# A change to a kernel

A Trainium2 kernel in Tile for eight cores. Each change is traced through the code before it is run; then its result is given, and at the end why.

## The inputs

From the reference program:

~~~python
D_MODEL = 1024
BATCH = 1
SEQ = 256
DEPTH = 1
HEAD_DIM = 64
NSA_KV_GROUPS = 2
NSA_HEADS = (D_MODEL // 2) // HEAD_DIM
NSA_HPG = NSA_HEADS // NSA_KV_GROUPS
NSA_WIDTH = NSA_HEADS * HEAD_DIM
NSA_BRANCHES = 3
CMP_BLOCK = 32
CMP_STRIDE = 16
CMP_HIDDEN = 256
SEL_BLOCK = 64
SEL_TOPN = 16
WINDOW = 512
DIFF_QK_DIM = 64
DIFF_V_DIM = 2 * DIFF_QK_DIM
DIFF_HEADS = (D_MODEL - NSA_WIDTH) // DIFF_V_DIM
DIFF_WIDTH = DIFF_HEADS * DIFF_V_DIM
MIX_WIDTH = NSA_WIDTH + DIFF_WIDTH
N_ATTN_HEADS = NSA_HEADS + DIFF_HEADS
OFF_NSA_KV = NSA_WIDTH
OFF_NSA_GATE = OFF_NSA_KV + NSA_BRANCHES * 2 * NSA_KV_GROUPS * HEAD_DIM
OFF_DIFF_Q = OFF_NSA_GATE + NSA_HEADS * NSA_BRANCHES
OFF_DIFF_K = OFF_DIFF_Q + DIFF_HEADS * 2 * DIFF_QK_DIM
OFF_DIFF_V = OFF_DIFF_K + DIFF_HEADS * 2 * DIFF_QK_DIM
IN_COLS = OFF_DIFF_V + DIFF_WIDTH
REL_BUCKETS = 32
REL_MAX_DIST = 128
PEER_HEADS = 8
PEER_NKEYS = 128
PEER_EXPERTS = PEER_NKEYS ** 2
PEER_TOPK = 16
PEER_QDIM = 256
QBLOCK = 128
def setup_float32(seed: int = 0) -> dict:
    key = jax.random.key(0)
    ks = jax.random.split(key, 22)
    f32 = jnp.float32
    L, D = DEPTH, D_MODEL
    def nrm(k, shape, sd):
        return sd * jax.random.normal(k, shape, f32)
    return {
        'x': nrm(ks[0], (BATCH, SEQ, D), 1.0),
        'c': nrm(ks[1], (BATCH, D), 1.0),
        'rel_bias': nrm(ks[2], (REL_BUCKETS, N_ATTN_HEADS), 0.5),
        'ada_w': nrm(ks[3], (L, D, 6 * D), 0.5 * D ** -0.5),
        'ada_b': nrm(ks[4], (L, 6 * D), 0.02),
        'norm1_g': 1.0 + nrm(ks[5], (L, D), 0.02),
        'norm2_g': 1.0 + nrm(ks[6], (L, D), 0.02),
        'w_in': nrm(ks[7], (L, D, IN_COLS), D ** -0.5),
        'w_out': nrm(ks[8], (L, MIX_WIDTH, D), MIX_WIDTH ** -0.5),
        'cmp_pos': nrm(ks[9], (L, 2, CMP_BLOCK, HEAD_DIM), 0.02),
        'cmp_w1': nrm(ks[10], (L, 2, CMP_BLOCK * HEAD_DIM, CMP_HIDDEN), (CMP_BLOCK * HEAD_DIM) ** -0.5),
        'cmp_w2': nrm(ks[11], (L, 2, CMP_HIDDEN, HEAD_DIM), CMP_HIDDEN ** -0.5),
        'lam_q1': nrm(ks[12], (L, DIFF_QK_DIM), 0.1),
        'lam_k1': nrm(ks[13], (L, DIFF_QK_DIM), 0.1),
        'lam_q2': nrm(ks[14], (L, DIFF_QK_DIM), 0.1),
        'lam_k2': nrm(ks[15], (L, DIFF_QK_DIM), 0.1),
        'diff_subln_g': 1.0 + nrm(ks[16], (L, DIFF_V_DIM), 0.02),
        'peer_wq': nrm(ks[17], (L, D, PEER_HEADS * PEER_QDIM), D ** -0.5),
        'peer_sub_keys': nrm(ks[18], (L, 2, PEER_NKEYS, PEER_QDIM // 2), (PEER_QDIM // 2) ** -0.5),
        'peer_u': nrm(ks[19], (L, PEER_EXPERTS, D), D ** -0.5),
        'peer_v': nrm(ks[20], (L, PEER_EXPERTS, D), 1.0),
        'final_g': 1.0 + nrm(ks[21], (D,), 0.02),
    }
def setup_float32(seed=0):
    import zlib
    import numpy as np
    out = dict(_drawn_inputs(seed))
    spreads = {}
    factors = {'norm1_g': 4.566,
     'cmp_pos': 22.009,
     'lam_q1': 2.972,
     'lam_q2': 21.916,
     'diff_subln_g': 19.554,
     'final_g': 7.544,
     'norm2_g': 3.745}
    for name, (base, spread) in spreads.items():
        noise = np.random.default_rng([zlib.crc32(name.encode()), seed]).standard_normal(out[name].shape)
        drawn = base * np.exp(spread * noise) if base else spread * noise
        out[name] = __import__('jax').numpy.asarray(drawn.astype(out[name].dtype))
    for name, factor in factors.items():
        out[name] = (out[name] * factor).astype(out[name].dtype)
    return out
def setup_inputs():
    return {k: jnp.asarray(v).astype(jnp.bfloat16) for k, v in setup_float32(0).items()}
~~~

## The kernel

This version passes the check below. Parts that the changes do not touch are left out, as marked.

~~~python
import math
import ml_dtypes
import numpy as np
import concourse.bass as bass
from concourse import mybir
A = mybir.AluOpType
F = mybir.ActivationFunctionType
X = mybir.AxisListType.X
BF = mybir.dt.bfloat16
F32 = mybir.dt.float32
I32 = mybir.dt.int32
CORES = ("core_a", "core_b", "hbm")
NEG = -1e30
def input_shard_spec():
    return {
        "c": (None, CORES),
        "ada_w": (None, CORES, None),
        "peer_u": (None, CORES, None),
        "peer_v": (None, CORES, None),
    }
def _consts():
    c = np.zeros((128, 128 * 4 + 2 + 512), np.float32)
# ... lines 23 to 35 left out
def _codes():
    t = [(a << 4) | b for a in range(2) for b in range(16)]
    t += [(a << 4) | b for a in (2, 3) for b in range(5)]
    t += [(a << 4) | b for a in range(4, 16) for b in range(3)]
    row = np.concatenate([np.arange(128), np.arange(128), np.array(t)]).astype(np.int32)
    return np.broadcast_to(row, (128, row.size)).copy()
LAM_INIT = 0.8 - 0.6 * math.exp(-0.3 * 0)
def kernel(tc, ins, outs):
    with tc.manual_schedule():
        _body(tc, ins, outs[0])
def _body(tc, ins, out):
    nc = tc.nc
    V, S, G, T, SY = nc.vector, nc.scalar, nc.gpsimd, nc.tensor, nc.sync
    mm = T.matmul
    cst = nc.inline_tensor(_consts(), name="cst")
    cstu = nc.inline_tensor(_codes(), name="cstu")
    gate = nc.dram_tensor("gate", [16, 1], F32)
    gateb = nc.dram_tensor("gateb", [16, 1], BF)
    dd = nc.dram_tensor("dtoep", [12, 512], BF)
    with tc.sbuf_pool(name="sb", bufs=1) as sb, tc.psum_pool(name="pa", bufs=4) as pa, tc.psum_pool(
        name="pb", bufs=2
    ) as pb, tc.psum_pool(name="pt", bufs=2) as ptp, tc.sbuf_pool(name="unp", bufs=2) as unp:
        def st(shape, dt, name, tag=None):
            return sb.tile(shape, dt, name=name, tag=tag or name)
        def PA(shape=(128, 512), dt=F32):
            return pa.tile(list(shape), dt, name="pa")
        def PB(shape=(128, 512), dt=F32):
            return pb.tile(list(shape), dt, name="pb")
        def PT(shape=(128, 1024), dt=BF):
            return ptp.tile(list(shape), dt, name="pt")
        cs = st([128, 514 + 512], BF, "cs")
        ccol = st([128, 1], BF, "ccol")
        xn = st([128, 2, 1024], BF, "xn", "xn")
# ... lines 69 to 71 left out
        S.dma_start(out=cs[:, 0:514], in_=cst[:, 0:514])
        SY.dma_start(out=ccol[:], in_=ins["c"].rearrange("o p -> p o"))
        xv = ins["x"].rearrange("o (j p) d -> p (o j) d", p=128)
        SY.dma_start(out=xn[:, 0], in_=xv[:, 0])
        SY.dma_start(out=ada1[:], in_=ins["ada_w"][0, :, 0:2048])
        SY.dma_start(out=xn[:, 1], in_=xv[:, 1])
        S.preload_act_table_set("natural_log_exp_and_others")
        S.dma_start(out=relx[0:32, :], in_=ins["rel_bias"][:, :])
        S.dma_start(out=cs[:, 514:1026], in_=cst[:, 514:1026])
        pid = SY.partition_id()
        pidG = G.partition_id()
        pidS = S.partition_id()
        ident, anti, iota, ones, vld, Eoh = (
            cs[:, 0:128], cs[:, 128:256], cs[:, 256:384], cs[:, 384:512], cs[:, 512:513], cs[:, 514:1026],
        )
        vrow = st([73, 128], BF, "vrow")
        G.dma_start(out=vrow[0:48, :], in_=ins["ada_b"].rearrange("o (k p) -> (o k) p", p=128))
        G.dma_start(out=vrow[48:56, :], in_=ins["norm1_g"].rearrange("o (k p) -> (o k) p", p=128))
        G.dma_start(out=vrow[56:64, :], in_=ins["norm2_g"].rearrange("o (k p) -> (o k) p", p=128))
        G.dma_start(out=vrow[64:72, :], in_=ins["final_g"].rearrange("(k p) -> k p", p=128))
        G.dma_start(out=vrow[72:73, :], in_=ins["diff_subln_g"][:, :])
        W = ins["w_in"].rearrange("o (k p) n -> p (o k) n", p=128)
        wa = st([128, 8, 963], BF, "wa", "wa")
        g64 = (pid // 4) * 64
        d128 = (pid // 2) * 128
        par = pid % 2
        def load_w(dst, n, src):
            SY.dma_start(out=wa[:, :, dst : dst + n], in_=W[:, :, bass.ds(src, n)])
        w1 = st([128, 16, 64], BF, "w1")
        posr = st([16, 128], BF, "posr")
        ada2 = st([128, 4096], BF, "ada2")
        w2 = st([64, 2, 4, 64], BF, "w2")
        xo = st([32, 1024], BF, "xo")
        woN = st([128, 4, 1024], BF, "woN")
        woD = st([128, 4, 1024], BF, "woD")
        wq = st([128, 8, 256], BF, "wq")
        skr = st([128, 2, 128], BF, "skr")
        codes = st([128, 256 + 78], I32, "codes")
        vv = st([128, 16, 1024], BF, "vv")
        U = ins["peer_u"].rearrange("o (n p) d -> p (o n) d", p=128)
        Vd = ins["peer_v"].rearrange("o (n p) d -> p (o n) d", p=128)
        ngate = iter(range(16))
        def hold(ap):
            i = next(ngate)
            SY.dma_start(out=(gate if ap.dtype == F32 else gateb)[i : i + 1, :], in_=ap)
        mod1 = st([128, 8, 16], F32, "mod1")
        mod2 = st([128, 8, 32], F32, "mod2")
# ... lines 119 to 121 left out
        H = st([128, 8, 8, 32], BF, "H")
        RT = [st([128, 3, 16], BF, f"RT{j}") for j in range(2)]
        GR = [st([128, 8, 256], BF, f"GR{j}") for j in range(2)]
        rR = [st([128, 8, 128], BF, f"rR{j}") for j in range(2)]
        fin = [st([128, 8, 128], BF, f"fin{j}") for j in range(2)]
        allb = [mod1, mod2, hidA, rN, rD, H, *RT, *GR, *rR, *fin]
        with tc.collective(replica_groups=[list(range(8))], shared_outs=[b[:] for b in allb], sems=len(allb)) as cc:
            sem = iter(cc.sems)
            def xchg(dst, src, **kw):
                s = next(sem)
                n = cc.remote_dma_broadcast_einops(dst, src, remote_sem=s, **kw)
                cc.wait_inc(s, n, acquire=[dst])
# ... lines 134 to 147 left out
            junk = st([128, 128], BF, "junk")
            hT = st([128, 8, 256], BF, "hT")
            rstd1 = st([128, 2], F32, "rstd1")
            XP = [PA() for _ in range(4)]
            def rsqrt(dst, src, tmp, scale):
                S.activation(tmp, src, F.Ln, scale=scale, bias=epst[:, 0:1])
                S.activation(dst, tmp, F.Exp, scale=-0.5)
            def xp(k):
                return XP[k // 2][:, (k % 2) * 256 : (k % 2) * 256 + 256]
            def x_half(j):
                S.activation(hT[:, 4 * j : 4 * j + 4].rearrange("p a b -> p (a b)"), xn[:, j], F.Square, accum_out=ss[:, j : j + 1])
                rsqrt(rstd1[:, j : j + 1], ss[:, j : j + 1], ss[:, j : j + 1], 1.0 / 1024)
                dhi = st([128, 128], BF, f"dhi{j}")
                dlo = st([128, 128], BF, f"dlo{j}")
                V.tensor_scalar_mul(dhi[:], ident, rstd1[:, j : j + 1])
                V.scalar_tensor_tensor(out=dlo[:], in0=ident, scalar=rstd1[:, j : j + 1], in1=dhi[:], op0=A.mult, op1=A.subtract)
                return dhi, dlo
            def x_mm(j, d, ks=range(8)):
                for k in ks:
                    for i in range(2):
                        mm(xp(k)[:, j * 128 : (j + 1) * 128], lhsT=xn[:, j, k * 128 : (k + 1) * 128], rhs=d[i][:], start=(i == 0), stop=(i == 1))
            wt = ptp.tile([128, 512], F32, name="pt")
            def warm(n):
                for _ in range(n):
                    mm(wt[:], lhsT=ident, rhs=cs[:, 0:512], start=True, stop=True)
            d0 = x_half(0)
            x_mm(0, d0, range(4))
            pm = PB()
            for n in range(16):
                mm(pm[:, 2 * n : 2 * n + 2], lhsT=ada1[:, n * 128 : (n + 1) * 128], rhs=sil[:], start=True, stop=True)
            pd = PB()
            mm(pd[0:12, :], lhsT=relx[:], rhs=Eoh[0:33, :], start=True, stop=True)
            dsb = st([12, 512], BF, "dsb")
            S.copy(dsb[:], pd[0:12, :])
            m1s = st([128, 16], F32, "m1s")
            V.reduce_sum(m1s[:], pm[:, 0:32].rearrange("p (j h) -> p j h", h=2), axis=X)
            xchg(mod1[:], m1s[:], repeat="R p f -> S p R f")
            G.dma_start(out=dd[:, :], in_=dsb[:])
            bN = st([128, 256], BF, "bN")
            base = dd[bass.ds(pidG, 1), 0:16]
            G.dma_start(out=bN[:], in_=bass.AP(dd, base.offset, [[1, 128], [1, 256]]))
            bD = st([128, 256], BF, "bD")
            base = dd[bass.ds(pidG // 2 + 8, 1), bass.ds((1 - pidG % 2) * 16, 16)]
            G.dma_start(out=bD[:], in_=bass.AP(dd, base.offset, [[32, 8], [1, 16], [1, 256]]))
            lamq = st([128, 4, 64], BF, "lamq")
            for i, n in enumerate(("lam_q1", "lam_k1", "lam_q2", "lam_k2")):
# ... lines 194 to 208 left out
            hold(m1s[0:1, 0:1])
            SY.dma_start(out=posr[:], in_=ins["cmp_pos"].rearrange("o v (a b) d -> (o v) a (b d)", b=2)[bass.ds(par, 1)].rearrange("v a f -> (v a) f"))
            load_w(128, 64, 768 + g64)
            load_w(192, 64, 1024 + g64)
            SY.dma_start(
                out=w1[:],
                in_=ins["cmp_w1"].rearrange("o v (a p) h -> p (o v) a h", p=128)[:, bass.ds(par, 1), :, bass.ds((pid // 2) * 64, 64)].rearrange("p v a h -> p (v a) h"),
            )
            load_w(256, 64, pid * 64)
# ... lines 218 to 222 left out
            load_w(448, 128, 2328 + d128)
            SY.dma_start(out=w2[:, 0], in_=ins["cmp_w2"][0, 0].rearrange("(q p) n -> p q n", p=64))
            SY.dma_start(out=w2[:, 1], in_=ins["cmp_w2"][0, 1].rearrange("(q p) n -> p q n", p=64))
            shA = st([128, 8], F32, "shA")
            a1 = st([128, 8], F32, "a1")
# ... lines 228 to 231 left out
            V.tensor_add(shA[:], m1r[:, 0:8], bT[:, 0:8])
            hL = st([128, 8, 256], BF, "hL")
            xf = st([128, 8, 256], F32, "xf", "woD")
            for k in range(8):
                if k % 2 == 0:
                    V.tensor_scalar(out=hT[:, k], in0=xp(k), scalar1=a1[:, k : k + 1], scalar2=shA[:, k : k + 1], op0=A.mult, op1=A.add)
                else:
                    S.activation(hT[:, k], xp(k), F.Identity, scale=a1[:, k : k + 1], bias=shA[:, k : k + 1])
            def xf_(*ks):
                for k in ks:
                    S.activation(xf[:, k], xp(k), F.Identity, scale=a1[:, k : k + 1], bias=shA[:, k : k + 1])
                    if k % 2 == 0:
                        G.tensor_tensor(out=hL[:, k], in0=xf[:, k], in1=hT[:, k], op=A.subtract)
            xf_(0, 1)
            def proj(c0, n=128, lo=False, pool=PA):
                p = pool()
                for k in range(8):
                    mm(p[0:n, 0:256], lhsT=wa[:, k, c0 : c0 + n], rhs=hT[:, k], start=(k == 0), stop=(k == 7 and not lo))
                for k in (0, 2, 4, 6, 1, 3, 5, 7) if lo else ():
                    mm(p[0:n, 0:256], lhsT=wa[:, k, c0 : c0 + n], rhs=hL[:, k], start=False, stop=(k == 7))
                return p
            tok = st([128, 2, 256], BF, "tok")
            p = proj(0, pool=PB)
            S.copy(tok[0:64, 0, :], p[0:64, 0:256])
            V.tensor_copy(tok[64:128, 0, 0:255], p[0:64, 1:256])
            S.copy(tok[0:64, 1, :], p[64:128, 0:256])
            V.tensor_copy(tok[64:128, 1, 0:255], p[64:128, 1:256])
            xf_(2)
            p = proj(128, pool=PB)
            kT = st([128, 256], BF, "kT")
            S.copy(kT[:], p[:, 0:256])
            pp_ = PT()
            T.transpose(pp_[:, 0:16], posr[:], ident[0:16, 0:16])
            posT = st([128, 16], BF, "posT")
            V.tensor_copy(posT[:], pp_[:, 0:16])
            ph = PB()
            for a in range(16):
                mm(ph[0:64, 0:30], lhsT=w1[:, a], rhs=tok[:, :, 2 * a : 2 * a + 225 : 16], start=(a == 0), stop=(a == 15))
            for a in range(16):
                mm(ph[0:64, 32:33], lhsT=w1[:, a], rhs=posT[:, a : a + 1], start=(a == 0), stop=(a == 15))
            p = proj(256, 64, pool=PB)
            qT = st([128, 256], BF, "qT")
            pb_ = st([64, 1], F32, "pb_")
# ... lines 275 to 281 left out
            V.tensor_scalar_max(hu[:], hu[:], -50.0)
            S.activation(hu[:], hu[:], F.Exp, scale=-2.0 * math.sqrt(2.0 / math.pi))
            V.tensor_scalar_add(hu[:], hu[:], 1.0)
            V.reciprocal(hu[:], hu[:])
            hid = st([64, 30], BF, "hid")
            V.tensor_mul(hid[:], hu[:], hx[:])
            xchg(hidA[:], hid[:], repeat="R p f -> S p R f")
            S.mul(qT[0:64, :], p[0:64, 0:256], 0.125)
            V.tensor_scalar_mul(qT[64:128, :], p[0:64, 0:256], 0.125)
            xf_(3, 4, 5, 6, 7)
            for k in (1, 3, 5, 7):
                V.tensor_sub(hL[:, k], xf[:, k], hT[:, k])
            hold(hu[0:1, 0:1])
            SY.dma_start(out=ada2[:], in_=ins["ada_w"][0, :, 2048:6144])
            SY.dma_start(out=xo[:], in_=ins["x"][0, bass.ds(pid * 32, 32), :])
            SY.dma_start(out=woN[:], in_=ins["w_out"][0, 0:512].rearrange("(h p) n -> p h n", p=128))
            SY.dma_start(out=woD[:], in_=ins["w_out"][0, 512:1024].rearrange("(h p) n -> p h n", p=128))
            un0 = st([128, 2, 1024], BF, "un0", "xn")
            SY.dma_start(out=un0[:], in_=U[:, 0:2])
            un1 = unp.tile([128, 2, 1024], BF, name="un")
            SY.dma_start(out=un1[:], in_=U[:, 2:4])
            def maxes(segs, name):
                nm = st([128, len(segs)], F32, name + "m")
                for i, (ap, w) in enumerate(segs):
                    V.tensor_reduce(out=nm[:, i : i + 1], in_=ap, axis=X, op=A.max, negate=True)
                return nm
            def exps(segs, nm, name):
                sm = st([128, len(segs)], F32, name + "s")
                P = []
                for i, (ap, w) in enumerate(segs):
                    pt = st([128, w], BF, f"{name}p{i}")
                    S.activation(pt[:], ap, F.Exp, bias=nm[:, i : i + 1], accum_out=sm[:, i : i + 1])
                    P.append(pt)
                V.reciprocal(sm[:], sm[:])
                return P, sm
            def diag(scal, name):
                d = st([128, 128], BF, name)
                V.tensor_scalar_mul(d[:], ident, scal)
                return d
            def nsa_logits(j):
                w = 128 * (j + 1)
                L = [PA(), PA()]
                for b in range(2):
                    mm(L[b][:, 0:w], lhsT=anti, rhs=bN[:, 128 - 128 * j : 256], start=True, stop=False)
                    mm(L[b][:, 0:w], lhsT=qT[b * 64 : (b + 1) * 64, j * 128 : (j + 1) * 128], rhs=kT[b * 64 : (b + 1) * 64, 0:w], start=False, stop=True)
                return [(L[b][:, 0:w], w) for b in range(2)]
            pN = PB()
            def nsa_coef(j, sm):
                c = st([128, 2], F32, f"cf{j}")
                V.tensor_mul(c[:], sm[:], gt[:, j, 1:3])
                return [diag(c[:, i : i + 1], f"dn{j}{i}") for i in range(2)]
            def nsa_pt(j, P, dgn):
                pp = PA()
                for b in range(2):
                    for s in range(j + 1):
                        c = b * (j + 1) + s
                        mm(pp[:, c * 128 : (c + 1) * 128], lhsT=P[b][:, s * 128 : (s + 1) * 128], rhs=dgn[b][:], start=True, stop=True)
                pT_ = st([128, 256 * (j + 1)], BF, f"pT{j}")
                S.copy(pT_[:], pp[:, 0 : 256 * (j + 1)])
                return pT_
            def nsa_o(j, pT_):
                for b in range(2):
                    for s in range(j + 1):
                        c = b * (j + 1) + s
                        mm(pN[:, j * 128 : (j + 1) * 128], lhsT=vn[:, s, b * 128 : (b + 1) * 128], rhs=pT_[:, c * 128 : (c + 1) * 128], start=(c == 0), stop=False)
            s1 = nsa_logits(1)
            m1 = maxes(s1, "n1")
            s0 = nsa_logits(0)
            P1, sm1 = exps(s1, m1, "n1")
            m0 = maxes(s0, "n0")
            P0, sm0 = exps(s0, m0, "n0")
            p = proj(579, 128, True)
            dkT = st([128, 256], F32, "dkT")
            V.tensor_copy(dkT[:], p[:, 0:256])
            p = proj(707, 128, True)
            dqT = st([128, 8, 16], F32, "dqT")
            S.mul(
                dqT[:].unsqueeze(2),
                p[:, 0:256].rearrange("p (s q i) -> p s q i", s=8, q=2)[:, :, bass.ds(pidS % 2, 1), :],
                0.125,
            )
            lp = st([128, 2, 64], F32, "lp")
            V.tensor_mul(lp[:], lamq[:, 0::2, :], lamq[:, 1::2, :])
            ls = st([128, 2], F32, "ls")
            V.reduce_sum(ls[:], lp[:], axis=X)
            S.activation(ls[:], ls[:], F.Exp)
            nlam = st([128, 1], F32, "nlam")
            V.tensor_sub(nlam[:], ls[:, 1:2], ls[:, 0:1])
            V.tensor_scalar_add(nlam[:], nlam[:], -LAM_INIT)
            LD = [PA(), PA()]
            for m in range(2):
                mm(LD[m][:, 0:256], lhsT=anti, rhs=bD[:], start=True, stop=False)
                mm(LD[m][:, 0:256], lhsT=dqT[m * 64 : (m + 1) * 64].rearrange("p s i -> p (s i)"), rhs=dkT[m * 64 : (m + 1) * 64, :], start=False, stop=True)
            vn = st([128, 2, 384], BF, "vn")
            gt = st([128, 2, 3], F32, "gt")
            for j in range(2):
                p = PA()
                for k in range(8):
                    mm(p[:, 0:259], lhsT=hT[:, k, j * 128 : (j + 1) * 128], rhs=wa[:, k, 320:579], start=(k == 0), stop=(k == 7))
                V.tensor_scalar_max(gt[:, j], p[:, 256:259], -80.0)
                V.tensor_copy(
                    vn[:, j, 0:256].rearrange("p (b u d) -> p b u d", b=2, u=2),
                    p[:, 0:128].rearrange("p (b d) -> p b d", b=2).unsqueeze(2).to_broadcast([128, 2, 2, 64]),
                )
                S.copy(vn[:, j, 256:384], p[:, 128:256])
            S.activation(gt[:], gt[:], F.Exp, scale=-1.0)
            V.tensor_scalar_add(gt[:], gt[:], 1.0)
            V.reciprocal(gt[:], gt[:])
            V.tensor_mul(gt[:, 0, 0:1], gt[:, 0, 0:1], vld)
            dg1 = nsa_coef(1, sm1)
            dg0 = nsa_coef(0, sm0)
            sd = [(LD[m][:, 0:256], 256) for m in range(2)]
            md_ = maxes(sd, "dif")
            PD, smd = exps(sd, md_, "dif")
            V.tensor_mul(smd[:, 1:2], smd[:, 1:2], nlam[:])
            dg = [diag(smd[:, m : m + 1], f"dg{m}") for m in range(2)]
            pT1 = nsa_pt(1, P1, dg1)
            pT0 = nsa_pt(0, P0, dg0)
            pk = PB()
            for q in range(4):
                mm(pk[0:64, 0:30], lhsT=w2[:, 0, q], rhs=hidA[:, 2 * q, :], start=(q == 0), stop=(q == 3))
# ... lines 403 to 405 left out
            kc = st([64, 15], BF, "kc")
            S.copy(kc[:], pk[0:64, bass.ds((pidS // 4) * 15, 15)])
            vc = st([15, 128], BF, "vc")
            for u in range(2):
                S.copy(vc[:, u * 64 : (u + 1) * 64], pk[0:15, bass.ds((pidS // 4) * 64 + 64, 64)])
            pq = PA()
            for s in range(2):
                for m in range(2):
                    mm(pq[:, s * 128 : (s + 1) * 128], lhsT=PD[m][:, s * 128 : (s + 1) * 128], rhs=dg[m][:], start=(m == 0), stop=(m == 1))
            Lc = PA()
            for j in range(2):
                nb = 7 + 8 * j
                mm(Lc[:, j * 16 : j * 16 + nb], lhsT=anti, rhs=bN[:, 159 - 128 * j : 256 : 16], start=True, stop=False)
                mm(Lc[:, j * 16 : j * 16 + nb], lhsT=qT[0:64, j * 128 : (j + 1) * 128], rhs=kc[:, 0:nb], start=False, stop=True)
            pdT = st([128, 256], BF, "pdT")
            V.tensor_copy(pdT[:], pq[:, 0:256])
# ... lines 422 to 426 left out
            nsa_o(1, pT1)
            po = PA()
            for s in range(2):
                mm(po[:, 0:128], lhsT=pdT[:, s * 128 : (s + 1) * 128], rhs=vn[:, s, 256:384], start=(s == 0), stop=(s == 1))
# ... lines 431 to 434 left out
            V.tensor_copy(od[:], po[:, 0:128])
            pc_ = PB()
            for j in range(2):
                nb = 7 + 8 * j
                mm(pc_[0:nb, j * 128 : (j + 1) * 128], lhsT=Pc[j][:, 0:nb], rhs=dgc[j][:], start=True, stop=True)
            pTc = st([15, 256], BF, "pTc")
            V.tensor_copy(pTc[0:7, 0:128], pc_[0:7, 0:128])
            V.tensor_copy(pTc[:, 128:256], pc_[0:15, 128:256])
            mm(pN[:, 128:256], lhsT=vc[:, :], rhs=pTc[:, 128:256], start=False, stop=True)
            nsa_o(0, pT0)
            mm(pN[:, 0:128], lhsT=vc[0:7, :], rhs=pTc[0:7, 0:128], start=False, stop=True)
            sN = st([128, 8, 32], BF, "sN")
            S.copy(sN[:].rearrange("p s t -> p (s t)"), pN[:, 0:256])
            xchg(rN[:], sN[:], rearrange="R p S t -> S p R t")
            dgo = diag(so[:, 0:1], "dgo")
            pz = PA()
            mm(pz[:, 0:128], lhsT=od[:], rhs=dgo[:], start=True, stop=True)
            sD = st([128, 8, 16], BF, "sD")
            V.tensor_scalar_mul(sD[:], pz[:, 0:128].rearrange("p (s i) -> p s i", s=8), subg[:, 0:1])
            xchg(rD[:], sD[:], rearrange="R p S t -> S p R t")
            pm2 = PB()
            for n in range(32):
                mm(pm2[:, 2 * n : 2 * n + 2], lhsT=ada2[:, n * 128 : (n + 1) * 128], rhs=sil[:], start=True, stop=True)
            m2s = st([128, 32], F32, "m2s")
            V.reduce_sum(m2s[:], pm2[:, 0:64].rearrange("p (j h) -> p j h", h=2), axis=X)
# ... lines 460 to 465 left out
            def bk(ap, n=32):
                return ap.unsqueeze(2).to_broadcast([128, 8, n])
            def bt(ap, n=32):
                return ap.unsqueeze(1).to_broadcast([128, 8, n])
            uT = st([128, 16, 8, 128], BF, "uT")
            unw = st([128, 4, 2, 1024], BF, "unw", "wa")
            un = [un0[:], un1[:]] + [unw[:, i] for i in range(4)]
            hold(rD[0:1, 0, 0:1])
            SY.dma_start(out=wq[:], in_=ins["peer_wq"].rearrange("o (k p) n -> p (o k) n", p=128)[:, :, bass.ds(pid * 256, 256)])
            SY.dma_start(out=skr[:], in_=ins["peer_sub_keys"].rearrange("o v k d -> k (o v) d"))
            for i in range(2, 5):
                SY.dma_start(out=un[i], in_=U[:, 2 * i : 2 * i + 2])
            def u_transpose(e, eng=None):
                pu = PT()
                for k in range(8):
                    T.transpose(pu[:, k * 128 : (k + 1) * 128], un[e // 2][:, e % 2, k * 128 : (k + 1) * 128], ident)
                dst = uT[:, e].rearrange("p k t -> p (k t)")
                if eng is V:
                    V.tensor_copy(dst, pu[:])
                else:
                    S.copy(dst, pu[:])
            def u_pair(i, ev=None):
                u_transpose(2 * i, ev or V)
                u_transpose(2 * i + 1, S)
            iotaR = st([128, 128, 16], BF, "iotaR", "hT")
            V.tensor_copy(iotaR[:], iota.unsqueeze(2).to_broadcast([128, 128, 16]))
            u_pair(0)
            u_pair(1)
            rN2 = st([128, 4, 32], BF, "rN2")
            V.tensor_copy(rN2[0:64], rN[0:64, 0::2, :])
            S.copy(rN2[64:128], rN[64:128, 1::2, :])
            md = st([128, 32], F32, "md")
            V.reduce_sum(md[:], mod2[:].rearrange("p r f -> p f r"), axis=X)
            V.tensor_add(md[:], md[:], bT[:, 16:48])
            gA, shF, gF = md[:, 0:8], md[:, 8:16], md[:, 24:32]
            a2 = st([128, 8], F32, "a2")
            V.tensor_scalar_add(a2[:], md[:, 16:24], 1.0)
            V.tensor_mul(a2[:], a2[:], vt[:, 56:64])
            pw = PB()
            for c in range(8):
                d = pw[:, c * 32 : (c + 1) * 32]
                for h in range(4):
                    mm(d, lhsT=woN[:, h, c * 128 : (c + 1) * 128], rhs=rN2[:, h], start=(h == 0), stop=False)
                for h in range(4):
                    mm(d, lhsT=woD[:, h, c * 128 : (c + 1) * 128], rhs=rD[:, 2 * h : 2 * h + 2].rearrange("p a b -> p (a b)"), start=False, stop=(h == 3))
            u_pair(2)
            x1 = st([128, 8, 32], F32, "x1")
            V.tensor_mul(x1[:], pw[:, 0:256].rearrange("p (k t) -> p k t", k=8), bk(gA))
            V.tensor_add(x1[:], x1[:], xoT[:])
            def colnorm(xx, name, n):
                sq = st([128, 8, n], BF, name + "q")
                V.tensor_mul(sq[:], xx, xx)
                pn = PB()
                for k in range(8):
                    mm(pn[:, 0:n], lhsT=ones, rhs=sq[:, k], start=(k == 0), stop=(k == 7))
                r = st([128, n], F32, name + "r")
                rsqrt(r[:], pn[:, 0:n], r[:], 1.0 / 1024)
                return r
            r2 = colnorm(x1[:], "n2", 32)
            h2 = st([128, 8, 32], F32, "h2")
            V.tensor_mul(h2[:], x1[:], bk(a2[:]))
            V.tensor_mul(h2[:], h2[:], bt(r2[:]))
            hs = st([128, 8, 32], BF, "hs")
            V.tensor_add(hs[:], h2[:], bk(shF))
            xchg(H[:], hs[:], repeat="R p k t -> S p R k t")
            u_pair(3)
            u_pair(4)
            hold(H[0:1, 7, 7, 31:32])
            SY.dma_start(out=codes[:], in_=cstu[:, :])
            un6 = unp.tile([128, 2, 1024], BF, name="un")
            un7 = st([128, 2, 1024], BF, "un7", "xn")
            un += [un6[:], un7[:]]
            for i in range(5, 8):
                SY.dma_start(out=un[i], in_=U[:, 2 * i : 2 * i + 2])
            for i in range(1):
                SY.dma_start(out=vv[:, 2 * i : 2 * i + 2], in_=Vd[:, 2 * i : 2 * i + 2])
            psk = PT()
            skT = st([128, 2, 128], BF, "skT")
            for p_ in range(2):
                T.transpose(psk[:, p_ * 128 : (p_ + 1) * 128], skr[:, p_], ident)
            V.tensor_copy(skT[:].rearrange("p a b -> p (a b)"), psk[:, 0:256])
            qp = st([128, 2, 2, 8, 16], BF, "qp")
            for p_ in range(2):
                pq_ = PB()
                for k in range(8):
                    mm(pq_[:, 0:256], lhsT=wq[:, k, p_ * 128 : (p_ + 1) * 128], rhs=H[:, :, k, :], start=(k == 0), stop=(k == 7))
                V.tensor_copy(qp[:, p_].rearrange("p j r i -> p r j i"), pq_[:, 0:256].rearrange("p (r j i) -> p r j i", r=8, j=2))
            act = st([128, 16, 256], BF, "act", "ada2")
            def uphase(e2):
                p = PA()
                for i in range(2):
                    for k in range(8):
                        mm(p[:, i * 256 : (i + 1) * 256], lhsT=uT[:, 2 * e2 + i, k], rhs=H[:, :, k, :], start=(k == 0), stop=(k == 7))
                S.activation(act[:, 2 * e2 : 2 * e2 + 2].rearrange("p a t -> p (a t)"), p[:], F.Gelu_apprx_tanh)
            iota16 = iota[:, 0:16]
            psb = []
            for j in range(2):
                p = PB()
                for p_ in range(2):
                    mm(p[:, p_ * 128 : (p_ + 1) * 128], lhsT=qp[:, p_, j].rearrange("p r i -> p (r i)"), rhs=skT[:, p_], start=True, stop=True)
                psb.append(p)
            zs = []
            rts_ = []
            def topk(j):
                v16 = st([128, 2, 16], F32, f"v16{j}")
                w_ = st([128, 2, 128], F32, f"w_{j}", ("ada1", "w1")[j])
                w2_ = st([128, 2, 128], F32, f"w2_{j}", ("w2", "xo")[j])
                yield
                V.scalar_tensor_tensor(out=w_[:].rearrange("p a b -> p (a b)").bitcast(I32), in0=psb[j][:, 0:256].bitcast(I32), scalar=-128, in1=codes[:, 0:256], op0=A.bitwise_and, op1=A.bitwise_or)
                for p_ in range(2):
                    yield
# ... lines 577 to 584 left out
                for o, a0, na, nb in ((0, 0, 2, 16), (32, 2, 2, 5), (42, 4, 12, 3)):
                    yield
                    V.tensor_tensor(
                        out=cand[:, o : o + na * nb].rearrange("p (a b) -> p a b", b=nb),
                        in0=v16[:, 0, a0 : a0 + na].unsqueeze(2).to_broadcast([128, na, nb]),
                        in1=v16[:, 1, 0:nb].unsqueeze(1).to_broadcast([128, na, nb]),
                        op=A.add,
                    )
                yield
                V.scalar_tensor_tensor(out=cand[:].bitcast(I32), in0=cand[:].bitcast(I32), scalar=-256, in1=codes[:, 256:334], op0=A.bitwise_and, op1=A.bitwise_or)
                cw = st([128, 78], F32, f"cw{j}")
                best = st([128, 16], F32, f"best{j}")
# ... lines 597 to 618 left out
                rt = st([128, 3, 16], BF, f"rt{j}")
                zs.append(z)
                oh = st([128, 2, 16, 16], BF, f"oh{j}")
                yield
                V.tensor_tensor(out=oh[:], in0=abf[:, 0:2].unsqueeze(3).to_broadcast([128, 2, 16, 16]), in1=iota16.unsqueeze(1).unsqueeze(1).to_broadcast([128, 2, 16, 16]), op=A.is_equal)
                yield
                V.tensor_mul(oh[:], oh[:], abf[:, 2:4].unsqueeze(2).to_broadcast([128, 2, 16, 16]))
                yield
                with nc.allow_low_precision("small exact integers"):
# ... lines 628 to 631 left out
                V.tensor_scalar_mul(rt[:, 2], be[:], z[:, 0:1])
                rts_.append(rt)
            def run(*gens):
                live = list(gens)
                while live:
                    for g in list(live):
                        try:
                            next(g)
                        except StopIteration:
                            live.remove(g)
            def steps(g, n):
                for _ in range(n):
                    next(g)
            def send_rt(j, rt):
                prt = PT()
                for q in range(3):
                    T.transpose(prt[0:16, q * 128 : (q + 1) * 128], rt[:, q], ident)
                rts = st([16, 3, 8, 16], BF, f"rts{j}")
                S.copy(rts[:].rearrange("k q s i -> k (q s i)"), prt[0:16, 0:384])
                xchg(RT[j][:], rts[:], rearrange="R k q S i -> S (R k) q i")
            late = st([128, 2, 2, 2048], BF, "late", "wa")
            wv = late[:, 0].rearrange("p j (e r i) -> p j e r i", e=16, r=8)
            o1 = late[:, 1, 0].rearrange("p (c t) -> p c t", t=16)
            o2 = late[:, 1, 1].rearrange("p (c t) -> p c t", t=16)
            GS = [st([128, 8, 16, 16], BF, f"GS{j}", ("xn", "hL")[j]) for j in range(2)]
            def onehots(j):
                def b(q):
                    return RT[j][:, q, :].unsqueeze(1).to_broadcast([128, 128, 16])
                V.tensor_tensor(out=o2, in0=iotaR[:], in1=b(1), op=A.is_equal)
                V.tensor_tensor(out=o1, in0=iotaR[:], in1=b(0), op=A.is_equal)
                V.tensor_tensor(out=o1, in0=o1, in1=b(2), op=A.mult)
            def gates_mm(j):
                for i4 in range(4):
                    pg = PB()
                    for i in range(4):
                        t = i4 * 4 + i
                        mm(pg[:, i * 128 : (i + 1) * 128], lhsT=o2[:, :, t], rhs=o1[:, :, t], start=True, stop=True)
                    S.copy(GS[j][:].rearrange("p s e t -> p t (s e)")[:, i4 * 4 : i4 * 4 + 4, :], pg[:].rearrange("p (t c) -> p t c", t=4))
                xchg(GR[j][:], GS[j][:].rearrange("p s e t -> p s (e t)"), rearrange="R p S f -> S p R f")
            def load_v(lo, hi, ap):
                hold(ap)
                for i in range(lo, hi):
                    SY.dma_start(out=vv[:, 2 * i : 2 * i + 2], in_=Vd[:, 2 * i : 2 * i + 2])
            t0, t1 = topk(0), topk(1)
            steps(t0, 8)
            while not rts_:
                next(t0, None)
                next(t1, None)
            send_rt(0, rts_[0])
            run(t1)
            load_v(1, 3, zs[0][0:1, :])
            u_pair(5, S)
            send_rt(1, rts_[1])
            S.preload_act_table_set("gelu_apprx_tanh_and_others")
            for e2 in range(4):
                uphase(e2)
            u_pair(6, S)
            load_v(3, 8, zs[1][0:1, :])
            onehots(0)
            uphase(4)
            u_pair(7, S)
            uphase(5)
            gates_mm(0)
            onehots(1)
            uphase(6)
            uphase(7)
            gates_mm(1)
            acv = act[:].rearrange("p e (r j i) -> p e r j i", r=8, j=2)
            sR = [st([128, 8, 8, 16], BF, f"sR{j}", ("woN", "woD")[j]) for j in range(2)]
            def weigh(j):
                gr = GR[j][:].rearrange("p r (e i) -> p e r i", e=16)
                for e in range(0, 16, 4):
                    V.tensor_mul(wv[:, j, e : e + 4], acv[:, e : e + 4, :, j, :], gr[:, e : e + 4])
            def vphase(j):
                p = [PA(), PA()]
                for e in range(16):
                    for d in range(8):
                        mm(p[d // 4][:, (d % 4) * 128 : (d % 4 + 1) * 128], lhsT=vv[:, e, d * 128 : (d + 1) * 128], rhs=wv[:, j, e].rearrange("p r i -> p (r i)"), start=(e == 0 and d % 4 == 0), stop=(e == 15 and d % 4 == 3))
                for h in range(2):
                    (S.copy, V.tensor_copy)[h](
                        sR[j][:, :, h * 4 : h * 4 + 4, :].rearrange("p s d i -> p d s i"),
                        p[h][:].rearrange("p (d s i) -> p d s i", d=4, s=8),
                    )
                xchg(rR[j][:], sR[j][:].rearrange("p s d t -> p s (d t)"), rearrange="R p S f -> S p R f")
            def final(j):
                pf = PB()
                for r in range(8):
                    mm(pf[:, 0:128], lhsT=ident, rhs=rR[j][:, r], start=(r == 0), stop=(r == 7))
# ... lines 720 to 732 left out
                for h in range(2):
                    (SY, S)[h].dma_start(out=ov[j][:, 4 * h : 4 * h + 4], in_=fin[j][:, 4 * h : 4 * h + 4])
            weigh(0)
            S.preload_act_table_set("natural_log_exp_and_others")
            vphase(0)
            weigh(1)
# ... lines 739 to 742 left out
~~~

## The check

Each version is built for the chip and then run in the instruction-level simulator with its race detector on. The run must end, and the outputs must be finite and agree with the reference within bounds. A version can fail by a data race, a semaphore race, a deadlock, NaN or inf, wrong values, a read of memory that it has not written, or a refusal by the build. The simulator fills memory that was never written with NaN and refuses most reads of bytes that still belong to an earlier tile. Tile gives a tile its slot at its first write; tiles of one tag take their slots in the order in which the code first writes them, while other ready work may be reordered; a deadlock over slots is found when the kernel is built.

## Change 1, to the kernel above

~~~diff
--- before.py
+++ after.py
@@ -178,9 +178,9 @@
             pd = PB()
             mm(pd[0:12, :], lhsT=relx[:], rhs=Eoh[0:33, :], start=True, stop=True)
             dsb = st([12, 512], BF, "dsb")
-            S.copy(dsb[:], pd[0:12, :])
             m1s = st([128, 16], F32, "m1s")
             V.reduce_sum(m1s[:], pm[:, 0:32].rearrange("p (j h) -> p j h", h=2), axis=X)
+            V.tensor_copy(dsb[:], pd[0:12, :])
             xchg(mod1[:], m1s[:], repeat="R p f -> S p R f")
             G.dma_start(out=dd[:, :], in_=dsb[:])
             bN = st([128, 256], BF, "bN")
@@ -243,23 +243,24 @@
                     if k % 2 == 0:
                         G.tensor_tensor(out=hL[:, k], in0=xf[:, k], in1=hT[:, k], op=A.subtract)
             xf_(0, 1)
-            def proj(c0, n=128, lo=False, pool=PA):
+            def proj(c0, n=128, pool=PA, more=False):
                 p = pool()
                 for k in range(8):
-                    mm(p[0:n, 0:256], lhsT=wa[:, k, c0 : c0 + n], rhs=hT[:, k], start=(k == 0), stop=(k == 7 and not lo))
-                for k in (0, 2, 4, 6, 1, 3, 5, 7) if lo else ():
-                    mm(p[0:n, 0:256], lhsT=wa[:, k, c0 : c0 + n], rhs=hL[:, k], start=False, stop=(k == 7))
+                    mm(p[0:n, 0:256], lhsT=wa[:, k, c0 : c0 + n], rhs=hT[:, k], start=(k == 0), stop=(k == 7 and not more))
                 return p
+            def proj_lo(p, c0):
+                for k in (0, 2, 4, 6, 1, 3, 5, 7):
+                    mm(p[:, 0:256], lhsT=wa[:, k, c0 : c0 + 128], rhs=hL[:, k], start=False, stop=(k == 7))
             tok = st([128, 2, 256], BF, "tok")
             p = proj(0, pool=PB)
             S.copy(tok[0:64, 0, :], p[0:64, 0:256])
             V.tensor_copy(tok[64:128, 0, 0:255], p[0:64, 1:256])
             S.copy(tok[0:64, 1, :], p[64:128, 0:256])
             V.tensor_copy(tok[64:128, 1, 0:255], p[64:128, 1:256])
-            xf_(2)
             p = proj(128, pool=PB)
             kT = st([128, 256], BF, "kT")
             S.copy(kT[:], p[:, 0:256])
+            xf_(2, 3, 4, 5, 6, 7)
             pp_ = PT()
             T.transpose(pp_[:, 0:16], posr[:], ident[0:16, 0:16])
             posT = st([128, 16], BF, "posT")
@@ -288,18 +289,18 @@
             xchg(hidA[:], hid[:], repeat="R p f -> S p R f")
             S.mul(qT[0:64, :], p[0:64, 0:256], 0.125)
             V.tensor_scalar_mul(qT[64:128, :], p[0:64, 0:256], 0.125)
-            xf_(3, 4, 5, 6, 7)
             for k in (1, 3, 5, 7):
                 V.tensor_sub(hL[:, k], xf[:, k], hT[:, k])
+            pdk = proj(579, 128, PB, True)
+            pdq = proj(707, 128, PB, True)
             hold(hu[0:1, 0:1])
+            un0 = st([128, 2, 1024], BF, "un0", "xn")
+            SY.dma_start(out=un0[:], in_=U[:, 0:2])
             SY.dma_start(out=ada2[:], in_=ins["ada_w"][0, :, 2048:6144])
             SY.dma_start(out=xo[:], in_=ins["x"][0, bass.ds(pid * 32, 32), :])
             SY.dma_start(out=woN[:], in_=ins["w_out"][0, 0:512].rearrange("(h p) n -> p h n", p=128))
             SY.dma_start(out=woD[:], in_=ins["w_out"][0, 512:1024].rearrange("(h p) n -> p h n", p=128))
-            un0 = st([128, 2, 1024], BF, "un0", "xn")
-            SY.dma_start(out=un0[:], in_=U[:, 0:2])
             un1 = unp.tile([128, 2, 1024], BF, name="un")
-            SY.dma_start(out=un1[:], in_=U[:, 2:4])
             def maxes(segs, name):
                 nm = st([128, len(segs)], F32, name + "m")
                 for i, (ap, w) in enumerate(segs):
@@ -325,7 +326,6 @@
                     mm(L[b][:, 0:w], lhsT=anti, rhs=bN[:, 128 - 128 * j : 256], start=True, stop=False)
                     mm(L[b][:, 0:w], lhsT=qT[b * 64 : (b + 1) * 64, j * 128 : (j + 1) * 128], rhs=kT[b * 64 : (b + 1) * 64, 0:w], start=False, stop=True)
                 return [(L[b][:, 0:w], w) for b in range(2)]
-            pN = PB()
             def nsa_coef(j, sm):
                 c = st([128, 2], F32, f"cf{j}")
                 V.tensor_mul(c[:], sm[:], gt[:, j, 1:3])
@@ -350,14 +350,14 @@
             P1, sm1 = exps(s1, m1, "n1")
             m0 = maxes(s0, "n0")
             P0, sm0 = exps(s0, m0, "n0")
-            p = proj(579, 128, True)
+            proj_lo(pdk, 579)
             dkT = st([128, 256], F32, "dkT")
-            V.tensor_copy(dkT[:], p[:, 0:256])
-            p = proj(707, 128, True)
+            V.tensor_copy(dkT[:], pdk[:, 0:256])
+            proj_lo(pdq, 707)
             dqT = st([128, 8, 16], F32, "dqT")
             S.mul(
                 dqT[:].unsqueeze(2),
-                p[:, 0:256].rearrange("p (s q i) -> p s q i", s=8, q=2)[:, :, bass.ds(pidS % 2, 1), :],
+                pdq[:, 0:256].rearrange("p (s q i) -> p s q i", s=8, q=2)[:, :, bass.ds(pidS % 2, 1), :],
                 0.125,
             )
             lp = st([128, 2, 64], F32, "lp")
@@ -388,6 +388,7 @@
             V.tensor_scalar_add(gt[:], gt[:], 1.0)
             V.reciprocal(gt[:], gt[:])
             V.tensor_mul(gt[:, 0, 0:1], gt[:, 0, 0:1], vld)
+            pN = PB()
             dg1 = nsa_coef(1, sm1)
             dg0 = nsa_coef(0, sm0)
             sd = [(LD[m][:, 0:256], 256) for m in range(2)]
@@ -473,7 +474,8 @@
             hold(rD[0:1, 0, 0:1])
             SY.dma_start(out=wq[:], in_=ins["peer_wq"].rearrange("o (k p) n -> p (o k) n", p=128)[:, :, bass.ds(pid * 256, 256)])
             SY.dma_start(out=skr[:], in_=ins["peer_sub_keys"].rearrange("o v k d -> k (o v) d"))
-            for i in range(2, 5):
+            SY.dma_start(out=codes[:], in_=cstu[:, :])
+            for i in range(1, 4):
                 SY.dma_start(out=un[i], in_=U[:, 2 * i : 2 * i + 2])
             def u_transpose(e, eng=None):
                 pu = PT()
@@ -488,9 +490,8 @@
                 u_transpose(2 * i, ev or V)
                 u_transpose(2 * i + 1, S)
             iotaR = st([128, 128, 16], BF, "iotaR", "hT")
-            V.tensor_copy(iotaR[:], iota.unsqueeze(2).to_broadcast([128, 128, 16]))
+            G.tensor_copy(iotaR[:], iota.unsqueeze(2).to_broadcast([128, 128, 16]))
             u_pair(0)
-            u_pair(1)
             rN2 = st([128, 4, 32], BF, "rN2")
             V.tensor_copy(rN2[0:64], rN[0:64, 0::2, :])
             S.copy(rN2[64:128], rN[64:128, 1::2, :])
@@ -508,7 +509,6 @@
                     mm(d, lhsT=woN[:, h, c * 128 : (c + 1) * 128], rhs=rN2[:, h], start=(h == 0), stop=False)
                 for h in range(4):
                     mm(d, lhsT=woD[:, h, c * 128 : (c + 1) * 128], rhs=rD[:, 2 * h : 2 * h + 2].rearrange("p a b -> p (a b)"), start=False, stop=(h == 3))
-            u_pair(2)
             x1 = st([128, 8, 32], F32, "x1")
             V.tensor_mul(x1[:], pw[:, 0:256].rearrange("p (k t) -> p k t", k=8), bk(gA))
             V.tensor_add(x1[:], x1[:], xoT[:])
@@ -528,14 +528,13 @@
             hs = st([128, 8, 32], BF, "hs")
             V.tensor_add(hs[:], h2[:], bk(shF))
             xchg(H[:], hs[:], repeat="R p k t -> S p R k t")
-            u_pair(3)
-            u_pair(4)
+            u_pair(1)
+            u_pair(2)
             hold(H[0:1, 7, 7, 31:32])
-            SY.dma_start(out=codes[:], in_=cstu[:, :])
             un6 = unp.tile([128, 2, 1024], BF, name="un")
             un7 = st([128, 2, 1024], BF, "un7", "xn")
             un += [un6[:], un7[:]]
-            for i in range(5, 8):
+            for i in range(4, 8):
                 SY.dma_start(out=un[i], in_=U[:, 2 * i : 2 * i + 2])
             for i in range(1):
                 SY.dma_start(out=vv[:, 2 * i : 2 * i + 2], in_=Vd[:, 2 * i : 2 * i + 2])
@@ -677,25 +676,30 @@
             while not rts_:
                 next(t0, None)
                 next(t1, None)
+            run(t1)
+            S.preload_act_table_set("gelu_apprx_tanh_and_others")
+            uphase(0)
+            uphase(1)
+            u_pair(3, S)
             send_rt(0, rts_[0])
-            run(t1)
-            load_v(1, 3, zs[0][0:1, :])
+            u_pair(4, S)
+            send_rt(1, rts_[1])
+            load_v(1, 5, RT[1][0:1, 0, 0:1])
+            uphase(2)
+            uphase(3)
             u_pair(5, S)
-            send_rt(1, rts_[1])
-            S.preload_act_table_set("gelu_apprx_tanh_and_others")
-            for e2 in range(4):
-                uphase(e2)
-            u_pair(6, S)
-            load_v(3, 8, zs[1][0:1, :])
             onehots(0)
             uphase(4)
+            uphase(5)
+            u_pair(6, S)
+            gates_mm(0)
+            load_v(5, 6, GR[0][0:1, 0, 0:1])
             u_pair(7, S)
-            uphase(5)
-            gates_mm(0)
             onehots(1)
             uphase(6)
             uphase(7)
             gates_mm(1)
+            load_v(6, 8, GR[1][0:1, 0, 0:1])
             acv = act[:].rearrange("p e (r j i) -> p e r j i", r=8, j=2)
             sR = [st([128, 8, 8, 16], BF, f"sR{j}", ("woN", "woD")[j]) for j in range(2)]
             def weigh(j):
~~~

### Trace

1. The hunks, in order.
 - `dsb` evacuation of `pd` moves from S to V, after the `m1s` reduction.
 - `proj` loses its `lo` branch and gains `more`; `proj_lo` is new and adds the `hL` terms. `xf_(2, ..., 7)` moves up, after `kT`.
 - `pdk` and `pdq` open in PB (2 buffers) before `hold(hu...)`. The `un0` load moves ahead of `ada2`, and the `un1` load moves away.
 - `pN = PB()` is created later. `dkT` and `dqT` read `pdk` and `pdq`.
 - After `hold(rD...)`: `codes` loads there, and the un loads become 1..3. `iotaR` moves to G. `u_pair(1)` and `u_pair(2)` move after the H exchange; un loads 4..7 follow `hold(H...)`.
 - The tail is reordered: uphases, `u_pair(3..7)`, `send_rt`, `gates_mm`, and `load_v` with gates on RT[1], GR[0] and GR[1]. Tags met there include "xn", "wa", "hL", un, PT, PB.

2. `dsb` on V. `V.tensor_copy(dsb[:], pd[0:12, :])` has one PSUM input and an SBUF bf16 output, and the Trainium skill's PSUM page allows VectorE to read PSUM. The reader `G.dma_start(out=dd[:, :], in_=dsb[:])` still comes after the write in the code, and tile dependencies carry the wait. Closed.

3. Does the held PB pair starve? The first writes in PB run: `proj(0)`, `proj(128)`, `ph`, `proj(256)`, `pdk`, `pdq`, `pk`, `pN`, `pc_`. `pdk` needs the `ph` slot, and `hid`, built from `ph`, is already sent. `pdq` needs the slot of `proj(256)`, whose readers `S.mul(qT[0:64...` and `V.tensor_scalar_mul(qT[64:128...` precede it in the code. Between opening and `proj_lo`, only `nsa_logits(1)` and `nsa_logits(0)` draw PSUM, from PA (2 + 2 of 4). XP's four PA tiles have had their last reader, `xf_(7)`, earlier. `pk` follows the copies that free `pdk`. No cycle here.

4. Do the open groups in `pdk` and `pdq` survive? Each tile is 512 fp32 columns, one 2 KiB bank. A `start=True` clears has_written bits only in its own bank and quadrants, and the matmuls in between write PA banks. The last `proj_lo` term is k=7, with `stop=(k == 7)`, and the first term has `more=True`, so the sum continues. `hL` even k comes from G and odd k from `V.tensor_sub`, all earlier than `proj_lo`. Values unchanged.

5. Reuse of "woD": `xf` takes 8*256*4 = 8192 bytes and `woD` 4*1024*2 = 8192. The `woD` DMA still comes after the eight subtractions. For `un0` in "xn", the previous owner is `xn`, last read by the `x_mm` matmuls; part of that region is left out, but `hT` needs all of `xp(k)` and `hold(hu...)` comes long after. Closed.

6. un loads. `un1` and `un6` are the two unp tiles. `un[2..5]` are slices of `unw` ("wa"), first written after the last `wa` projection in the code. Loads 1..3 then 4..7 cover every index, each before its `u_pair`. `late` reuses "wa", and its first write is in `onehots(0)`. The last `unw` reader is `u_pair(5, S)`, which stands just before `onehots(0)`. That edge holds.

7. `iotaR` on G: source and destination are SBUF bf16, so no PSUM operand; its tag "hT" was last read by the `vn` projections and the `hL` subtractions, all earlier. The first reader is `onehots(0)`. `codes` has its own tag, and its only readers shown are in `topk`, part of which is left out. Both close.

8. uphase inputs: `uphase(e2)` reads `uT[2*e2]` and `uT[2*e2+1]`. Pairs 0, 1, 2 precede uphases 0 and 1; pair 3 precedes 2 and 3; 4 precedes uphase 4; 5 precedes 5; 6 and 7 precede 6 and 7. All are written first.

9. Gates and V loads: `load_v` covers 1..4, 5, 6..7, and index 0 loads earlier, so all 16 vv rows arrive. The printed `hold` calls number 4 + 3 = 7 of 16. RT and GR are bf16 and go to `gateb`. Each gate's exchange is issued before its hold in the code. Fine.

10. Tag "xn" at the tail. Its owners in first-write order are `xn`, `un0`, `un7` and `GS[0]`, from `GS = [st(..., f"GS{j}", ("xn", "hL")[j])`; the pool has `bufs=1`, so there is one slot. `un7` is first written by the DMA of `un[7]`. Its readers are the 16 transposes of `u_pair(7, S)`. `GS[0]` is first written by `S.copy(GS[0]...` inside `gates_mm(0)`. Question: does the last `un7` read still precede that write? Before the change the order was `u_pair(7, S)`, `uphase(5)`, `gates_mm(0)`. After it the order is `u_pair(6, S)`, `gates_mm(0)`, `load_v(5, 6, ...)`, `u_pair(7, S)`. The order is inverted.

11. Running `gates_mm(0)`. i4=0: four matmuls fill the first `pg`; S reaches the copy into `GS[0]`, which needs the "xn" slot, so it waits for the release of `un7`. i4=1: four matmuls fill the second `pg`. i4=2: the third `pg` needs a PB slot, and both are held by tiles awaiting S copies that cannot run. PE stands there. The release of `un7` needs the `un[7]` transposes, which lie behind these matmuls on PE. On S, the copies of `uT[14]` and `uT[15]` also lie behind the blocked GS copy. The circle is GS copy, un7 release, transposes of pair 7, third `pg`, GS copy.

12. Can reordering break it? The body runs under `tc.manual_schedule()`, and the code's order is what PE and S receive. MATMULs on PE keep program order by the Trainium skill's TensorE page, and ScalarE is strict FIFO. A scheduler free to lift the transposes over the waiting `pg` could escape, but nothing printed asks for that. GS[1] in "hL" has no such problem: the last `hL` read is in `proj_lo`.

13. Weighing. Races, values and the PSUM groups closed in steps 2 to 9. The one fault is the slot cycle on "xn", reached without dependence on timing when slots are assigned in the written order. The forecast is a deadlock over slots, found when the kernel is built.

Verdict before the run: it deadlocks (chance of passing: 4 in 100).

### Result

The version deadlocked.

~~~text
concourse.bass_interp.DeadlockException: Deadlock detected!
Tile pb_1219 (needed by I-1220, InstMatmult from kernel.py::667) is waiting for a slot of tag 'pb' (without tag= or offset=, a tile's tag is its name) of pool 'pb' (bufs=2); all of that tag's slots are held by pb_1207, pb_1213.
Tile GS0_916 (needed by I-1212, InstTensorCopy from kernel.py::668) is waiting for a slot of tag 'xn' of pool 'sb' (bufs=1); all of that tag's slots are held by un7_876.
If the tiles on a line above must be live at the same time, raise bufs= for their tag or give some of them another tag.
Core 0, ins I-1218, InstTensorCopy from kernel.py::668 deadlocked waiting for instruction I-1212, InstTensorCopy from kernel.py::668 to start in instruction I-1218
Core 0, ins I-1221, InstMatmult from kernel.py::667 deadlocked waiting for instruction I-1220, InstMatmult from kernel.py::667 to start in instruction I-1221
Core 0, ins I-1222, InstMatmult from kernel.py::667 deadlocked waiting for instruction I-1220, InstMatmult from kernel.py::667 to start in instruction I-1222
Core 0, ins I-1224, InstTensorCopy from kernel.py::668 deadlocked waiting for instruction I-1223, InstMatmult from kernel.py::667 to complete in instruction I-1224
Core 0, ins I-1224, InstTensorCopy from kernel.py::668 deadlocked waiting for instruction I-1220, InstMatmult from kernel.py::667 to complete in instruction I-1224
Core 0, ins I-1224, InstTensorCopy from kernel.py::668 deadlocked waiting for instruction I-1222, InstMatmult 
~~~

## Trying a fix

Steps 10 and 11 found it: `GS0_916` waits for the one "xn" slot that `un7_876` holds, and `pb_1219` for a slot held by `pb_1207` and `pb_1213`. The cut message shows no other tile. `u_pair(7, S)` must precede `gates_mm(0)`; "wa" and "hL" already close.

~~~diff
--- before.py
+++ after.py
@@ -693,7 +693,7 @@
             uphase(5)
             u_pair(6, S)
+            u_pair(7, S)
             gates_mm(0)
             load_v(5, 6, GR[0][0:1, 0, 0:1])
-            u_pair(7, S)
             onehots(1)
             uphase(6)
~~~

The sixteen transposes of pair 7 now stand before the first write of `GS[0]`. They need only the `un[7]` load, queued before every later V gate, and PT slots freed by the `uT` copies. The new order adds no tile and no bytes. A second fault hidden by the build stop remains possible, mainly in the moved PB groups or left-out lines, but the printed slots and gates close. Chance of passing: 89 in 100.

The patched version passed the check.

The pass confirms that writing `u_pair(7, S)` before `gates_mm(0)` cures the fault, on code not run on a chip. It adds no wait beyond that order. What it gives up is the place of pair 7's transposes behind `gates_mm(0)` and its exchange; the rest of the change stays. A tag of its own for `GS[0]`, 4096 bytes per partition, would be another place to mend; whether it fits was not tested.

## Why change 1 failed

A one-slot tag passes on only after the earlier tile's last reader, and under `tc.manual_schedule()` PE and S keep the written order. The first part follows from `bufs=1`; the trace inferred the second and the deadlock bears it out. The kernel before the change had the same tags but ran `u_pair(7, S)` before `gates_mm(0)`, so the old owner of "xn" was finished with before `GS[0]` was written.

On a chip. The build stops while the instructions are being ordered, so no program exists and nothing reaches a chip.

The trace in hindsight. The forecast was right, by the real cause. Step 1 is false in a detail. It says "`xf_(2, ..., 7)` moves up": only `xf_(3, 4, 5, 6, 7)` moved up, while `xf_(2)` moved down, past `proj(128, pool=PB)` and the `kT` copy. Nothing later rests on it. Step 6 says that loads 1..3 and 4..7 cover every index, but they leave out index 0, which the `un0` load brings. Step 3's list of PB tiles leaves out `pm` and `pd`, which are written before `proj(0)`; its conclusion does not rest on them.

Step 3's claim that `hid` comes from `ph` rests partly on left-out lines. The patched version keeps every other line of the change, so its simulator pass is consistent with steps 2 to 9. No second fault showed.

To carry over. When calls are reordered in a manually scheduled Tile kernel, list the owners of each tag whose slots are reused and check whether the old owner's last read still precedes the new owner's first write. Where it does not, follow what those reads wait for. The inversion deadlocks only if they stand behind, or depend on, the new write itself or something that waits for it, as the transposes here stood on PE behind a third `pg`.
